# A change to a kernel

A Trainium2 kernel in raw Bass. Each change is traced through the code before it is run; then its result is given, and at the end why.

## The inputs

From the reference program:

~~~python
D_MODEL = 1024
BATCH = 1
SEQ = 512
DEPTH = 2
HEAD_DIM = 64
ROPE_DIMS = HEAD_DIM // 4
ROPE_THETA = 500000.0
Q_BLOCK = 128
CONV_W = 3
CONV_WIDTH = 512
DIFF_HEADS = 4
DIFF_V_DIM = 2 * HEAD_DIM
NSA_HEADS = 8
NSA_GROUPS = 2
NSA_HPG = NSA_HEADS // NSA_GROUPS
CMP_BLOCK = 32
CMP_STRIDE = 16
SEL_BLOCK = 64
SEL_TOPK = 16
N_LOCAL_SEL = 2
WINDOW = 512
PHI_HIDDEN = 128
BRANCH_WIDTH = 512
N_BRANCHES = 3
D_FF = 2816
ALPHA = (2 * DEPTH) ** 0.25
BETA = (8 * DEPTH) ** -0.25
LN_EPS = 1e-5
NEG = -1e30
BIG = 1e30
COL_SIZES = (CONV_WIDTH, CONV_WIDTH, CONV_WIDTH,
             DIFF_HEADS * 2 * HEAD_DIM, DIFF_HEADS * 2 * HEAD_DIM, DIFF_HEADS * DIFF_V_DIM,
             NSA_HEADS * HEAD_DIM, 6 * NSA_GROUPS * HEAD_DIM, N_BRANCHES * NSA_HEADS,
             N_BRANCHES * D_MODEL)
D_IN = sum(COL_SIZES)
SPLIT_POINTS = tuple(int(c) for c in np.cumsum(COL_SIZES)[:-1])
N_MIXERS = 2
N_A_LAYERS = (DEPTH + 1) // 2
N_B_LAYERS = DEPTH // 2
RMS_EPS = 1e-6
def setup_inputs(seed=0):
    out = dict(first_inputs(seed))
    for name, value in second_inputs(seed + 1).items():
        if name != "x":
            out[name + "_2"] = value
    return out
def setup_inputs(seed=0):
    import zlib
    import numpy as np
    out = dict(_drawn_inputs(seed))
    spreads = {}
    factors = {'diff_lambda': 2.957,
     'diff_subln': 6.569,
     'ffn_conv_b': 3.234,
     'a_gate_b_2': 8.0,
     'b_w1_2': 8.0,
     'b_w2_2': 8.0,
     'b_a0_2': 3.055,
     'b_a1_2': 3.023,
     'b_a2_2': 3.154,
     'b_gn_b_2': 8.0,
     'nsa_cmp_pos': 4.416,
     'a_conv_b_2': 3.256,
     'a_b_out_2': 3.48}
    for name, (base, spread) in spreads.items():
        noise = np.random.default_rng([zlib.crc32(name.encode()), seed]).standard_normal(out[name].shape)
        drawn = base * np.exp(spread * noise) if base else spread * noise
        out[name] = __import__('jax').numpy.asarray(drawn.astype(out[name].dtype))
    for name, factor in factors.items():
        out[name] = (out[name] * factor).astype(out[name].dtype)
    return out
~~~

## The kernel

This version passes the check below. Parts that the changes do not touch are left out, as marked.

~~~python
import concourse.bass as bass
from concourse import mybir
from concourse.alu_op_type import AluOpType as ALU
from contextlib import ExitStack
import math
import numpy as np
F32 = mybir.dt.float32
F32R = mybir.dt.float32r
ACT = mybir.ActivationFunctionType
AXX = mybir.AxisListType.X
P = 128
S = 512
D = 1024
KT = D // P
ST = S // P
DEPTH = 2
HD = 64
# ... lines 18 to 29 left out
RING = 4
CHUNK = 8 * P
# ... lines 32 to 73 left out
RC = S // P
QU = 4
CH = 64
NC = S // CH
RU = NC * KT // QU
U_WO = 3
SUB = 32
# ... lines 81 to 88 left out
C_TAIL = B_MFF + 2 * (C_HUP + C_HDN)
# ... lines 90 to 97 left out
B_R = B_V + KT
B_RWO = B_R + KT
B_TAIL1 = B_RWO + C_RWO
N_CHUNKS = B_TAIL1 + C_TAIL
SPLIT_RUNS = ((B_LRU, C_LRU_IN), (B_LRU_OUT, C_LRU_OUT + C_TAIL), (B_RWO, C_RWO + C_TAIL))
# ... lines 103 to 120 left out
for _name, _n in (("mask1", 2 * CH), ("mask2", 2 * CH), ("upper", SUB), ("lower", SUB), ("reset", S), ("ones", P), ("sel", NHR + 30)):
# ... lines 122 to 152 left out
def build(nc, a, out, stop=None):
    ctx = ExitStack()
    with ctx:
# ... lines 156 to 167 left out
        def over(name, first, n, dt=F32):
            return nc.alloc_sbuf_tensor_at(name, [P, n, S], dt, offset=arena_base + first * S * 4)[:]
        ring, RL = both("ring", [P, RING, CHUNK])
# ... lines 171 to 174 left out
        Z = over("Z", 16, 28)
        PROB, PT = Z[:, 0:8, :], Z[:, 8:12, :]
        Y, YL = over("Y", 44, 12), over("Y_lo", 44, 12, F32R)
# ... lines 178 to 190 left out
        RS = sb("RS", [P, S])
# ... lines 192 to 205 left out
        MEMT, CST2T, RELU = over("MEM", 64, 4), over("CST2", 68, 4), over("RELU", 68, 4)
# ... lines 207 to 210 left out
        SOLVE_TMP = nc.alloc_sbuf_tensor_at("SOLVE_TMP", [P, 2 * P], F32, offset=const_base)
        GSIG = sb("GSIG", [P, ST, 3, NH])
        CST = sb("CST", [P, NCST])
# ... lines 214 to 229 left out
        landed = [sem(f"landed{j}") for j in range(RING)]
        used = sem("used")
# ... lines 232 to 283 left out
        MID = CST[:, lane0:lane0 + 3 * KT * NC].rearrange("p (a n c) -> p a n c", a=3, n=KT)
        MN = MEMT.rearrange("p t n -> p (t n)").rearrange("p (k s) -> p k s", k=KT)
        CST2 = CST2T.rearrange("p t n -> p (t n)")
# ... lines 287 to 298 left out
        TURNING = [t.rearrange("p n s -> p (n s)").rearrange("p (l i c x) -> p l i c x", l=2, i=2, c=NC)
                   for t in (Y[:, 0:KT, :], Z[:, 8:16, :], Z[:, 16:24, :], YL[:, 0:KT, :])]
        BH, KH, VH, OUT_LOW = [[t[:, n // QU, n % 2, :, n % QU // 2 * CH:n % QU // 2 * CH + CH] for n in range(KT)] for t in TURNING]
        def by_chunk(x):
            return x.rearrange("p (c t) -> p c t", c=NC)
# ... lines 304 to 309 left out
        STAGE = Y[:, 11, :].rearrange("p (i c h t) -> p i c h t", i=2, c=RC, h=2)
        SOLVE = Z[:, 24:28, :].rearrange("p k s -> p (k s)").rearrange("p (i s t) -> p i s t", i=2, s=SUB)
        DIAG = [t.rearrange("p (e n t) -> p e n t", e=2, n=KT)[:, e]
                for t in (VSGF[:, 0:S], VSGF[:, S:2 * S], LEF[:, 0:S], LEF[:, S:2 * S]) for e in range(2)]
        BLOCKS = [Y[:, 8, i * QU * SUB:(i + 1) * QU * SUB].rearrange("p (q t) -> p q t", q=QU) for i in range(4)]
        ZI = CSF[:, 2 * QU * HD:2 * QU * HD + QU * SUB].rearrange("p (q t) -> p q t", q=QU)
        XT0 = CSF[:, 2 * QU * HD + QU * SUB:3 * QU * HD + QU * SUB]
        PU = RS[:].rearrange("p (a q i) -> p a q i", a=2, q=QU)
# ... lines 318 to 320 left out
        TMP = [RS[:], over("TMP", 72, 1)[:, 0, :]]
        LANES = []
        for L in range(2):
            if L == 0:
                g1, g2, bktok, vtok, xt = Y[:, 11, :], TMP[1], Y[:, 9, :], SOLVE_TMP[:, 0:QU * HD], XT0
            else:
                g1, g2, bktok, vtok, xt = Z[:, 24, :], Z[:, 25, :], Z[:, 26, :], Z[:, 27, 0:QU * HD], Z[:, 27, QU * HD:2 * QU * HD]
            LANES.append(dict(
                g1=g1.rearrange("p (q a t) -> p q a t", q=QU, a=2), g2=g2.rearrange("p (q a t) -> p q a t", q=QU, a=2),
                bktok=bktok.rearrange("p (a i e c) -> p a i e c", a=2, i=QU // 2, e=2),
                vtok=vtok.rearrange("p (i e c) -> p i e c", i=QU // 2, e=2), xt=xt.rearrange("p (q t) -> p q t", q=QU),
# ... lines 332 to 337 left out
        TOK_BK, TOK_V, KEY = twin(0, 0, 2 * P), ps[:, 0, 2 * P:4 * P], twin(0, 0, 2 * P)
        DECAY, BELOW, OFF = twin(2, 0, 2 * P), ps[:, 2, 3 * P:4 * P], ps[:, 2, 2 * P:3 * P]
        RIGHT, SOL, NEXT, OUTP = twin(4, 0, P), twin(4, P, 2 * P), twin(4, 2 * P, 3 * P), twin(6, 0, P)
# ... lines 341 to 347 left out
        def cst2(name, i=0, n=None):
            c, m = C2COL[name]
            return CST2[:, c + i:c + (m if n is None else i + n)]
# ... lines 351 to 376 left out
        lru_ea = sem("lru_ea")
        lru_m = sem("lru_m")
        scaled = sem("scaled")
        mq = sem("mq")
        mv = sem("mv")
        m_sc, m_max, m_exp, m_p, m_tr, m_pt, m_o = [sem(f"m_{k}") for k in ("sc", "max", "exp", "p", "tr", "pt", "o")]
        src_hi, src_lo = sem("src_hi"), sem("src_lo")
        mem_hi, mem_lo = sem("mem_hi"), sem("mem_lo")
        mup_r = sem("mup_r")
        mup = sem("mup")
        mix = sem("mix")
        rkv = sem("rkv")
        lora = sem("lora")
        lw = sem("lw")
        la = sem("la")
        kk = {k: sem(f"kk_{k}") for k in ("sum", "root", "cast", "done")}
        cum = sem("cum")
        rw = {k: sem(f"rw_{k}") for k in (
            "lora_a", "g2", "exp", "hat", "gram", "ext", "cut", "out0", "out1", "in", "solved", "back", "diag", "r", "prod", "bonus", "bv", "bias",
# ... lines 396 to 402 stand in the diff
        @block.sync
        def _(sp):
            for j in range(RING):
                sp.dma_start(ring[:, j, :], a["weights"][j]).then_inc(landed[j], 16)
                if j < 2:
                    for h in (2 * j, 2 * j + 1):
                        two = slice(2 * h, 2 * h + 2)
# ... lines 410 to 420 stand in the diff
                sp.dma_start(out[:, n:n + 2, :], X[:, n:n + 2, :]).then_inc(out_done, 16)
            sp.wait_ge(out_done, KT // 2 * 16)
        @block.tensor
        def _(pe):
            mm = nc.tensor.matmul
            def arrived(quad, j):
                pe.wait_ge(landed[j], quad * 16 + 16)
            def three(o, lh, ll, rh, rl, start, stop):
                mm(o, lh, rh, start=start, stop=False)
                mm(o, ll, rh, start=False, stop=False)
                return mm(o, lh, rl, start=False, stop=stop)
            def warm(bank, n, t=CST):
                for _ in range(n):
                    mm(ps[:, bank, :], cst("mean"), t[:, 0:S], start=True, stop=True)
            def tile(t, k):
                return t[k] if isinstance(t, list) else t[:, k, :]
            def w(j, k):
                return ring[:, j, k * P:k * P + P]
            def wh(j, k):
# ... lines 440 to 573 left out
            for l in range(DEPTH):
# ... lines 575 to 581 left out
                with pe.Fori(1, Z_DQ // RING) as i:
# ... lines 583 to 605 left out
                warm(7, 2)
# ... lines 607 to 693 left out
                warm(6, 2)
                spread(l, 0)
                warm(7, 2)
                first_quad(W0 + n_split(B_UP), 0, XH, XL, x1, l * KT, 1, (up_c, l * C_UP))
                with pe.Fori(1, C_UP // RING) as i:
# ... lines 699 to 721 left out
                warm(6, 2)
                spread(l, 1)
                warm(7, 2)
# ... lines 725 to 744 left out
            def gemm(first, tiles, hi, lo, free, base, src, bank=0, event=None, before=None, skewed=False, second=None, third=None, lanes=RING - 1, late=None):
# ... lines 746 to 768 left out
                if tiles > done * RING:
                    with pe.Fori(done, tiles // RING) as i:
# ... lines 771 to 773 left out
            def tail(l):
# ... lines 775 to 791 left out
                warm(0, 2)
# ... lines 793 to 827 left out
                warm(4, 2)
# ... lines 829 to 838 left out
                warm(1, 1)
                rms_spread(4 + 6 * l)
                warm(2, 3)
                for h in range(2):
                    U = B + B_MFF + h * (C_HUP + C_HDN)
                    gemm(U, C_HUP, AH, NL, mup_r, l * F2T + h * HALF, SRC[f"up{l}"] if h == 0 else None, 4, 5 + 6 * l if h == 0 else None)
                    with pe.Fori(0, 2) as i:
# ... lines 846 to 856 left out
                if l == 1:
                    warm(6, 3)
# ... lines 859 to 880 left out
            warm(3, 3)
# ... lines 882 to 907 left out
            def head_cast(bank, n):
                for b in range(ST):
                    for e in range(2):
                        own = b * 32 + 2 * n + e
                        ins = mm(ps[e * HD:e * HD + HD, bank, b * P:b * P + P], cst("ident")[:, own:own + 1].to_broadcast([P, HD]), ROWS,
# ... lines 913 to 928 left out
            for k in range(KT):
                ins = mm(ps[0:HD, 4, :], ring[:, 0, k * HD:k * HD + HD], MIX[1][k], start=(k == 0), stop=(k == KT - 1))
            ins.then_inc(lora, 1)
            pe.wait_ge(mix, 3 * KT)
            for k in range(KT):
                ins = mm(ps[HD:P, 5, :], ring[:, 0, 512 + k * HD:512 + k * HD + HD], MIX[0][k], start=(k == 0), stop=(k == KT - 1))
# ... lines 935 to 947 left out
            def lora_tiles(first, end):
                for n in range(first, end):
# ... lines 950 to 952 left out
                    mm(ps[:, 1 + n % 3, :], ring[0:HD, 2, n * P:n * P + P], TW, start=True, stop=True).then_inc(lora, 1)
                    ins = mm(ps[:, 4 + n % 3, :], ring[HD:P, 2, n * P:n * P + P], TA_, start=True, stop=True)
                    ins.then_inc(rw["lora_a"] if n < KT - 1 else used, 1)
            def value_tile(n, first=0, end=KT):
                c = B_V + n
                if first == 0:
                    pe.wait_ge(rkv, KT + n + 1)
                    arrived(c // RING, c % RING)
                for k in range(first, end):
                    ins = mm(ps[:, c % 4, :], w(c % RING, k), MIX[0][k], start=(k == 0), stop=(k == KT - 1))
                if end == KT:
                    ins.then_inc(used, 1)
                return ins
            lora_tiles(0, 3)
            pe.wait_ge(mix, 5 * KT)
            value_tile(0, 0, 3)
            lora_tiles(3, 5)
            value_tile(0, 3, 5)
            lora_tiles(5, KT)
            pe.wait_ge(rw["g2"], 1)
            value_tile(0, 5, 6).then_inc(used, 1)
            value_tile(0, 6)
            pe.wait_ge(lw, KT)
            pe.wait_ge(la, 3 + KT)
            pe.wait_ge(kk["root"], 2)
            def kk_cast(n):
                if n >= 2:
                    pe.wait_ge(kk["done"], n - 1)
                head_cast(4 + n % 2, n).then_inc(kk["cast"], 1)
            def diagonal_grams(n):
                pe.wait_ge(rw["hat"], n + 1)
                if n >= 1:
                    pe.wait_ge(rw["ext"], n)
                for c in range(NC):
                    own, t = slice(c % 2 * HD, c % 2 * HD + HD), slice(c * CH, c * CH + CH)
                    for h in range(2):
                        rows = slice(h * HD, h * HD + HD)
                        ins = mm(ps[own, 6 + h, t], BH[n][rows, c, :], AR[rows, 1, n, t], start=True, stop=True)
                ins.then_inc(rw["gram"], 1)
            kk_cast(0)
            kk_cast(1)
            value_tile(1)
            kk_cast(2)
# ... lines 996 to 1010 stand in the diff
            kk_cast(7)
            value_tile(5, 4)
            value_tile(6, 0, 4)
            diagonal_grams(5)
            value_tile(6, 4)
            diagonal_grams(6)
            value_tile(7)
            diagonal_grams(7)
            pe.wait_ge(mix, 6 * KT)
            def bonus(n):
                pe.wait_ge(rw["prod"], n + 1)
                if n >= 2:
                    pe.wait_ge(rw["bv"], n - 1)
                mm(ps[:, 4 + n % 2, :], cst2("ones"), TMP[n % 2], start=True, stop=True).then_inc(rw["bonus"], 1)
            for n in range(KT):
                c = B_R + n
                if n < RING:
                    pe.wait_ge(rkv, 2 * KT + n + 1)
                else:
                    pe.wait_ge(rw["r"], n - RING + 1)
                arrived(c // RING, c % RING)
                for k in range(KT):
                    ins = mm(ps[:, c % 4, :], w(c % RING, k), MIX[1][k], start=(k == 0), stop=(k == KT - 1))
# ... lines 1034 to 1043 stand in the diff
            def heads(first=0, end=QU // 2):
                for i in range(first, end):
                    for e, b in ((0, 0), (1, 1), (1, 0), (0, 1)):
                        yield i, e, b, slice(e * HD, e * HD + HD), slice(b * HD, b * HD + HD)
            def turn_tokens(u):
                B, n0, t, c = unit(u)
                for i in range(QU // 2):
                    x = slice(i * P, i * P + P)
                    for src, dst in zip(TURNING, (TOK_BK[:, 0, x], TOK_BK[:, 1, x], TOK_V[:, x])):
                        ins = nc.tensor.transpose(dst, src[:, u % 2, i, c, :], cst("ident"))
                ins.then_inc(rw["tr"], 1)
            def grams(src, u, dst):
                B, n0, t, c = unit(u)
                for i, e, b, rows, own in heads():
                    n = n0 + 2 * b + i
                    ins = mm(dst[own, e, i * 2 * CH:i * 2 * CH + 2 * CH].rearrange("p (a t) -> p a t", a=2), src[n][rows, c, :],
                             AR[rows, :, n, t], start=True, stop=True)
                return ins
            def decay_grams(u):
                if u >= 3:
                    pe.wait_ge(rw["out"], u - 2)
                grams(BH, u, DECAY).then_inc(rw["g1"], 1)
            def key_grams(u):
                pe.wait_ge(rw["tok"], u + 1)
                grams(KH, u, KEY).then_inc(rw["g2g"], 1)
            def blocks_below(u):
                B, n0, t, c = unit(u)
                pe.wait_ge(rw["g1m"], u + 1)
# ... lines 1072 to 1078 stand in the diff
                B, n0, t, c = unit(u)
                pe.wait_ge(rw["xd"], u + 1)
                pe.wait_ge(rw["zc"], u + 1)
                for q in range(QU):
                    for b in (0, HD):
                        ins = mm(OFF[b:b + SUB, q * SUB:q * SUB + SUB], ZI[b + SUB:b + HD, q, :],
                                 B["xd"][b + SUB:b + HD, q, :], start=True, stop=True)
                ins.then_inc(rw["xt1"], 1)
            def key_parts(u):
                B, n0, t, c = unit(u)
                pe.wait_ge(rw["g2m"], u + 1)
                pe.wait_ge(rw["yc"], u)
                for a, dst in ((1, RIGHT), (0, OUTP)):
                    for i, e, b, rows, own in heads():
                        ins = mm(dst[own, e, i * HD:i * HD + HD], B["g2"][own, 2 * e + i, a, :], B["vtok"][own, i, e, :],
                                 start=(i == 0), stop=False)
                ins.then_inc(rw["kp"], 1)
            def state_parts(u):
                B, n0, t, c = unit(u)
                pe.wait_ge(rw["kp"], u + 1)
                if c >= 1:
                    pe.wait_ge(rw["sh"], u - 1)
                for i, e, b, rows, own in heads():
                    mm(RIGHT[own, e, i * HD:i * HD + HD], AR[rows, 1, n0 + 2 * b + i, t], B["sh"][rows, 2 * b + i, :], start=False,
                       stop=(i == QU // 2 - 1))
                for i, e, b, rows, own in heads():
                    ins = mm(OUTP[own, e, i * HD:i * HD + HD], AR[rows, 0, n0 + 2 * b + i, t], B["sh"][rows, 2 * b + i, :],
                             start=False, stop=False)
                ins.then_inc(rw["p"], 1)
            def solution(u):
                B, n0, t, c = unit(u)
                pe.wait_ge(rw["xt1c"], u + 1)
# ... lines 1111 to 1117 stand in the diff
                pe.wait_ge(rw["utc"], u + 1)
                for i, e, b, rows, own in heads():
                    ins = mm(OUTP[own, e, i * HD:i * HD + HD], B["g1"][own, 2 * e + i, 0, :], PU[own, 1, 2 * e + i, :], start=False,
                             stop=(i == QU // 2 - 1))
                ins.then_inc(rw["y"], 1)
                if c < NC - 1:
                    for pair in (0, 1):
                        for i, e, b, rows, own in heads(pair, pair + 1):
                            mm(NEXT[rows, b, i * HD:i * HD + HD], B["bktok"][own, 0, i, e, :], PU[own, 1, 2 * e + i, :], start=True, stop=False)
                        for i, e, b, rows, own in heads(pair, pair + 1):
                            ins = mm(NEXT[rows, b, i * HD:i * HD + HD], B["bktok"][own, 1, i, e, :], B["vtok"][own, i, e, :], start=False, stop=True)
                    ins.then_inc(rw["s"], 1)
            def turn_output(u):
                pe.wait_ge(rw["yn"], u + 1)
                TURNED = turned_at(u)[0]
                for i in range(QU // 2):
                    ins = nc.tensor.transpose(TURNED[:, i::QU // 2, :], YTOK[u % 2][:, 2 * i:2 * i + 2, :].rearrange("p e x -> p (e x)"), cst("ident"))
                ins.then_inc(rw["yt"], 1)
            def gate(u):
                B, n0, t, c = unit(u)
                GATED = turned_at(u)[1]
                if u >= 1:
# ... lines 1140 to 1152 stand in the diff
                state_parts(u)
                if after:
                    turn_tokens(u + 1)
                solution(u)
                if after:
                    decay_grams(u + 1)
                outputs(u)
                if after:
                    blocks_below(u + 1)
                    key_grams(u + 1)
                    inverse(u + 1)
                if u >= 1:
                    gate(u - 1)
                    turn_output(u - 1)
                if after:
                    key_parts(u + 1)
            pe.wait_ge(rw["yc"], RU - 1)
            warm(0, 2)
            def last_turned():
                gate(RU - 1)
                turn_output(RU - 1)
                warm(6, 2)
            gemm(B_RWO, C_RWO, AH, OUT_LOW, t_ready, 32, SRC["rwo"], before=(QU, last_turned), skewed=True,
# ... lines 1176 to 1179 left out
        def _(act):
            av = nc.scalar.activation
            def round_chunk(quad, j):
                act.wait_ge(landed[j], quad * 16 + 16)
                av(RH[:, j, :], ring[:, j, :], ACT.Copy).then_inc(w_hi, 1)
            def ahead(quad, j, end=None):
                if end is None or quad * RING + j + 3 < end:
# ... lines 1187 to 1241 left out
            for l in range(DEPTH):
# ... lines 1243 to 1265 left out
                with act.Fori(1, Z_DQ // RING) as i:
                    for j in range(RING):
                        act.wait_ge(used, C + i * RING + (j + 1))
                        ahead(Q + i, j)
                        av(Z[:, bass.ds(i * RING + j, 1), :], ps[:, j:j + 1, :], ACT.Copy).then_inc(zc, 1)
# ... lines 1271 to 1386 left out
                def up(i, first):
                    for e in range(2):
                        act.wait_ge(up_h, l * FT + i * 2 + (e + 1))
                        for v in range(2):
# ... lines 1391 to 1395 left out
                            av(T1[:, j, :], ps[:, j, :], ACT.Identity, bias=PAR[:, bass.ds(f + PCOL["up_b"][0], 1)],
                               scale=PAR[:, bass.ds(f + (PCOL["up_w"][0] + 2 * 2 * FT), 1)]).then_inc(up_a, 1)
# ... lines 1398 to 1400 left out
                with act.Fori(1, C_UP // RING) as i:
# ... lines 1402 to 1419 left out
            def split_in(residual, gain, first=0, end=KT + 1):
                for n in range(first, end):
# ... lines 1422 to 1446 left out
            def copies(first, tiles, dst, at, done, func=ACT.Copy, cols=S, bias=None, bank=0, split=True, end=None):
                def quad(i):
                    for j in range(RING):
                        act.wait_ge(used, i * RING + (first + j + 1))
                        if split:
                            ahead(i + first // RING, j, end)
                        kw = {} if bias is None else {"bias": PAR2[:, bass.ds(i * RING + (bias + j), 1)]}
                        av(dst[:, bass.ds(i * RING + (at + j), 1), :], ps[:, bank + j:bank + j + 1, 0:cols], func, **kw).then_inc(done, 1)
                with act.Fori(0, tiles // RING - (end is not None)) as i:
                    quad(i)
                if end is not None:
# ... lines 1458 to 1462 left out
            def tail(l):
# ... lines 1464 to 1522 left out
                for h in range(2):
                    U = B + B_MFF + h * (C_HUP + C_HDN)
                    def up_squares(i, *tiles):
                        for j in tiles:
                            act.wait_ge(mup_r, i * RING + (4 + l * F2T + h * HALF + j + 1))
                            t = bass.ds(i * RING + j, 1) if h else slice(i * RING + j, i * RING + j + 1)
# ... lines 1529 to 1539 left out
                    else:
                        with act.Fori(0, C_HUP // RING) as i:
# ... lines 1542 to 1630 left out
            act.dma_start(CST2[:, 0:NCST2], a["cst2"]).then_inc(cst2_in, 16)
# ... lines 1632 to 1643 left out
            act.wait_ge(landed[3], B_LORA // RING * 16 + 16)
            av(G2W, ring[:, 3, :], ACT.Copy).then_inc(rw["g2"], 1)
# ... lines 1646 to 1665 left out
                av(MID[:, 0, n, :], MID[:, 0, n, :], ACT.Exp, scale=K0)
                av(MID[:, 1:3, n, :], MID[:, 1:3, n, :], ACT.Exp, scale=-K0)
                av(VH[n], by_chunk(N[:, n, :]), ACT.Exp, scale=K0)
                av(N[:, n, :], N[:, n, :], ACT.Exp, scale=-K0)
                if n >= 2:
                    act.wait_ge(rw["hat"], n - 1)
                av(by_chunk(Y[:, 8 + n % 2, :]), BH[n], ACT.Identity, scale=par2("k_a", n, 1), bias=GB[:, n:n + 1]).then_inc(rw["exp"], 1)
            def values(n):
                act.wait_ge(used, B_V + n + 1)
                act.wait_ge(rw["hat"], n + 1)
                av(VH[n], by_chunk(ps[:, (B_V + n) % 4, :]), ACT.Copy).then_inc(rkv, 1)
            def diagonal(n):
                act.wait_ge(rw["gram"], n + 1)
                if n >= 2:
                    act.wait_ge(rw[f"out{n % 2}"], n // 2 * 16)
                for h in range(2):
                    for b in range(P // SUB):
                        rows = slice(b * SUB, b * SUB + SUB)
                        ins = av(STAGE[rows, n % 2, :, h, :], ps[rows, 6 + h, :].rearrange("p (c t) -> p c t", c=RC)[:, :, rows], ACT.Copy)
# ... lines 1685 to 1691 stand in the diff
                for j in range(2):
# ... lines 1693 to 1699 stand in the diff
                values(n)
                if n + 4 < KT:
                    exps(n + 4)
                diagonal(n)
                if n == 3:
                    solve_in(0)
            act.wait_ge(rw["in"], RC * 16)
            solve_in(1)
            def solved(i):
# ... lines 1709 to 1732 stand in the diff
            def tokens_copied(u):
                B, n0, t = unit(u)
                act.wait_ge(rw["tr"], u + 1)
                av(B["bktok"].rearrange("p a i e c -> p a (i e c)"), TOK_BK, ACT.Copy)
                av(B["vtok"].rearrange("p i e c -> p (i e c)"), TOK_V, ACT.Copy).then_inc(rw["tok"], 1)
            def below_copied(u):
                B, n0, t = unit(u)
                act.wait_ge(rw["z"], u + 1)
                av(ZI.rearrange("p q j -> p (q j)"), BELOW, ACT.Copy).then_inc(rw["zc"], 1)
            def inverse_copied(u):
                B, n0, t = unit(u)
                act.wait_ge(rw["xt1"], u + 1)
                x = OFF.rearrange("p (q j) -> p q j", q=QU)
                for b in (0, HD):
                    ins = av(B["xt"][b:b + SUB, :, SUB:HD], x[b:b + SUB], ACT.Copy)
                ins.then_inc(rw["xt1c"], 1)
            def right_copied(u):
                B, n0, t = unit(u)
                act.wait_ge(rw["p"], u + 1)
                av(PU[:, 0].rearrange("p (b q) i -> p b (q i)", b=2), RIGHT, ACT.Copy).then_inc(rw["pt"], 1)
            def solution_copied(u):
                B, n0, t = unit(u)
                act.wait_ge(rw["ut"], u + 1)
                av(PU[:, 1].rearrange("p (b q) i -> p b (q i)", b=2), SOL, ACT.Copy).then_inc(rw["utc"], 1)
            def output_copied(u):
                B, n0, t = unit(u)
                act.wait_ge(rw["y"], u + 1)
                av(YTOK[u % 2].rearrange("p (i e) x -> p e i x", e=2), OUTP.rearrange("p e (i x) -> p e i x", i=2), ACT.Copy).then_inc(rw["yc"], 1)
            def output_squared(u):
                act.wait_ge(rw["center"], u + 1)
                av(YSQ, YTOK[u % 2], ACT.Square).then_inc(rw["sq"], 1)
            def output_root(u):
                act.wait_ge(rw["var"], u + 1)
                av(GN3, GN2, ACT.Sqrt, bias=par2("gn_eps"), scale=1.0 / HD).then_inc(rw["root"], 1)
            def output_high(u):
                B, n0, t = unit(u)
                act.wait_ge(rw["out"], u + 1)
                ins = av(four_heads(AH[:, n0:n0 + QU, t]), out_of(0, u % 2, u // 2), ACT.Copy)
                if u < 2 * (NC - 1):
                    ins.then_inc(rw["hi"], 1)
                else:
                    ins.then_inc(src_hi, QU)
            tokens_copied(0)
            below_copied(0)
            inverse_copied(0)
            for u in range(RU):
                after = u + 1 < RU
                right_copied(u)
                if u >= 1:
                    output_squared(u - 1)
                solution_copied(u)
                if u >= 1:
                    output_root(u - 1)
                if after:
                    tokens_copied(u + 1)
                if u in (1, 2):
                    bias(2 * u + 2)
                    bias(2 * u + 3)
                if U_WO <= u < U_WO + RING - 1:
                    round_chunk(B_RWO // RING, u - U_WO)
                output_copied(u)
                if after:
                    below_copied(u + 1)
                if u >= 2:
                    output_high(u - 2)
                if after:
                    inverse_copied(u + 1)
# ... lines 1800 to 1803 left out
            last_slot(B_RWO // RING)
            act.dma_start(MK, D3).then_inc(keys_moved, 16)
            av(MNH, MN, ACT.Copy).then_inc(mem_hi, 1)
            out_tiles(B_RWO, 8, gain(1, 1))
# ... lines 1808 to 1810 left out
        def _(dve):
# ... lines 1812 to 1939 left out
            for l in range(DEPTH):
# ... lines 1941 to 2098 left out
                with dve.Fori(0, C_UP // RING) as i:
                    for e in range(2):
                        for b in range(2):
# ... lines 2102 to 2104 left out
                            for k in (1, 0):
                                y = T1[:, j, 2 - k:S]
                                ins = stt(y, ps[:, j, 0:S - 2 + k], PAR[:, bass.ds(f + (PCOL["up_w"][0] + k * 2 * FT), 1)], y, ALU.mult, ALU.add)
# ... lines 2108 to 2112 left out
                        t = bass.ds(i * 2 + e, 1)
# ... lines 2114 to 2169 left out
            def remainders(lo, whole, base, first=0, end=KT):
                for n in range(first, end):
# ... lines 2172 to 2175 left out
            def tail(l):
# ... lines 2177 to 2205 left out
                for h in range(2):
                    U = B + B_MFF + h * (C_HUP + C_HDN)
                    def up(i, bank):
                        for j in range(RING):
                            dve.wait_ge(used, i * RING + (U + j + 1))
                            stt(RELU[:, j, :], ps[:, bank + j, :], 0.0, RS[:], ALU.max, ALU.mult).then_inc(mup_r, 1)
                            t = bass.ds(i * RING + j, 1) if h else slice(i * RING + j, i * RING + j + 1)
# ... lines 2213 to 2217 left out
                    else:
                        with dve.Fori(0, C_HUP // RING) as i:
# ... lines 2220 to 2352 left out
            def decay(n):
# ... lines 2354 to 2357 left out
                t4 = t.rearrange("p (c t) -> p c t", c=NC)
                v.tensor_copy(MID[:, 0:2, n, :], t4[:, :, CH // 2 - 1].unsqueeze(1).to_broadcast([P, 2, NC]))
                tt(MID[:, 2, n, :], t4[:, :, CH - 1], t4[:, :, CH // 2 - 1], ALU.subtract)
                tt(N[:, n, :].rearrange("p (c t) -> p c t", c=NC), t4, t4[:, :, CH // 2 - 1:CH // 2].to_broadcast([P, NC, CH]),
# ... lines 2362 to 2368 left out
            for n in range(KT):
# ... lines 2370 to 2380 left out
                a4, e4 = [x.rearrange("p (c t) -> p c t", c=NC) for x in (a, N[:, n, :])]
                stt(a4[:, :, 1:CH], a4[:, :, 1:CH], -1.0, e4[:, :, 0:CH - 1], ALU.mult, ALU.mult)
                stt(a4[:, :, 0], a4[:, :, 0], -1.0, MID[:, 0, n, :], ALU.mult, ALU.mult)
                tt(b, b, VH[n], ALU.mult).then_inc(rw["hat"], 1)
            def r_hat(n):
# ... lines 2386 to 2388 left out
                if n >= 2:
                    dve.wait_ge(rw["bonus"], n - 1)
                stt(by_chunk(TMP[n % 2]), by_chunk(AR[:, 0, n, :]), par2("r_k", n, 1), KH[n], ALU.mult, ALU.mult).then_inc(rw["prod"], 1)
            def bonus_value(n):
                dve.wait_ge(rkv, 4 + KT + n + 1)
                dve.wait_ge(rw["bonus"], n + 1)
                tt(by_chunk(N[:, n, :]), VH[n], by_chunk(ps[:, 4 + n % 2, :]), ALU.mult).then_inc(rw["bv"], 1)
            def solve(i, first, end):
                m = SOLVE[:, i]
                for s in range(first, end):
                    if s == 0:
                        v.memset(m.rearrange("p s t -> p (s t)")[:, ::SUB + 1], 1.0)
                        dve.drain()
                    rows, cols = SUB - 1 - s, s + 1
                    t = SOLVE_TMP[:, 0:rows * cols].rearrange("p (t r) -> p t r", t=rows)
                    tt(t, m[:, s, s + 1:SUB].unsqueeze(2).to_broadcast([P, rows, cols]),
                       m[:, s, 0:cols].unsqueeze(1).to_broadcast([P, rows, cols]), ALU.mult)
                    dve.drain()
                    ins = tt(m[:, s + 1:SUB, 0:cols], m[:, s + 1:SUB, 0:cols], t, ALU.add)
                    if s == SUB - 2:
                        ins.then_inc(rw["solved"], 1)
                    else:
                        dve.drain()
            dve.wait_ge(rw["in"], RC * 16)
            solve(0, 0, SUB - 1)
            for n in range(KT):
                r_hat(n)
                if n >= 2:
                    bonus_value(n - 2)
# ... lines 2418 to 2425 stand in the diff
            def masked(u, src, ready, mask, dst, done):
                B, n0, t, c = unit(u)
                dve.wait_ge(rw[ready], u + 1)
                m = cst2(mask).unsqueeze(1).to_broadcast([P, QU, 2 * CH]).rearrange("p (b q) x -> p b q x", b=2)
                tt(B[dst].rearrange("p (b q) a t -> p b q (a t)", b=2), src.rearrange("p b (q x) -> p b q x", q=2), m, ALU.mult).then_inc(rw[done], 1)
            def blocks_turned(u):
                B, n0, t, c = unit(u)
                dve.wait_ge(rw["x0"], u + 1)
                if u >= 2:
                    dve.wait_ge(rw["xt1"], u - 1)
                    dve.wait_ge(rw["xtd"], u - 1)
                v.transpose(B["xd"].rearrange("p q t -> p (q t)"), B["x0"].rearrange("p q t -> p (q t)")).then_inc(rw["xd"], 1)
            def per_head(t):
                return t.unsqueeze(2).to_broadcast([P, QU, HD])
            def centered(u):
                y = YTOK[u % 2]
                dve.wait_ge(rw["yc"], u + 1)
                v.tensor_reduce(GN1, y, AXX, ALU.add)
                dve.drain()
# ... lines 2445 to 2454 left out
            def gated(u):
# ... lines 2456 to 2460 left out
                tt(out, y, four_heads(par2("gn_g", n0, QU).unsqueeze(2).to_broadcast([P, QU, CH])), ALU.mult)
                dve.drain()
                tt(out, out, four_heads(N[:, n0:n0 + QU, t]), ALU.add)
                dve.drain()
                tt(out, out, g, ALU.mult).then_inc(rw["out"], 1)
            def output_low(u):
                B, n0, t, c = unit(u)
                if c < NC - 1:
                    dve.wait_ge(rw["hi"], u + 1)
                else:
                    dve.wait_ge(src_hi, HI0 + SRC["rwo"] + n0 + QU)
                ins = tt(out_of(3, u % 2, c), out_of(0, u % 2, c), four_heads(XHF[:, n0:n0 + QU, t]), ALU.subtract)
                if c == NC - 1:
                    ins.then_inc(src_lo, QU)
            def state(u):
                B, n0, t, c = unit(u)
                dve.wait_ge(rw["s"], u + 1)
                st = STATE[:, n0:n0 + QU, :]
                tt(st.rearrange("p (b q) i -> p b q i", b=2), NEXT.rearrange("p b (q i) -> p b q i", q=2),
# ... lines 2480 to 2489 stand in the diff
                if u >= 2:
                    gated(u - 2)
                if u >= 1:
                    variance(u - 1)
                if u + 2 < RU:
                    blocks_turned(u + 2)
                if after:
                    if u == 0:
                        dve.wait_ge(rw["back"], 32)
                    masked(u + 1, DECAY, "g1", "mask1", "g1", "g1m")
                if u >= 1:
                    normed(u - 1)
                if u < 2 * (NC - 1):
                    state(u)
                if after:
                    masked(u + 1, KEY, "g2g", "mask2", "g2", "g2m")
                if u >= 2:
                    output_low(u - 2)
                if after:
                    centered(u)
                if U_WO <= u < U_WO + RING - 1:
                    dve.wait_ge(w_hi, n_split(B_RWO) + u - U_WO + 1)
                    tt(RL[:, u - U_WO, :], ring[:, u - U_WO, :], RH[:, u - U_WO, :].bitcast(F32), ALU.subtract).then_inc(w_lo, 1)
# ... lines 2513 to 2523 left out
        def _(pool):
            def remainder(split, j):
                pool.wait_ge(w_hi, split + 1)
                nc.gpsimd.tensor_tensor(RL[:, j, :], ring[:, j, :], RH[:, j, :].bitcast(F32), ALU.subtract).then_inc(w_lo, 1)
            def remainders(split, quads):
                with pool.Fori(0, quads) as i:
# ... lines 2530 to 2540 left out
            for n in range(KT):
                pool.wait_ge(rw["ext"], n + 1)
                d = STAGE[:, n % 2].rearrange("p c h t -> p (c h) t")
                nc.gpsimd.tensor_tensor(d, d, cst2("upper").unsqueeze(1).to_broadcast([P, 2 * RC, SUB]), ALU.mult).then_inc(rw["cut"], 1)
# ... lines 2545 to 2547 left out
            for u in range(RU):
                B, c, n0 = LANES[u % 2], u // 2, QU * (u % 2)
                if u < 2:
                    pool.wait_ge(rw["diag"], 2 * NC * 16 * (u + 1))
# ... lines 2552 to 2554 left out
                nc.gpsimd.tensor_tensor(B["x0"], DIAG[c][:, n0:n0 + QU, :], cst2("lower").unsqueeze(1).to_broadcast([P, QU, SUB]),
                                        ALU.mult).then_inc(rw["x0"], 1)
                pool.wait_ge(rw["xd"], u + 1)
                if u < 2:
                    if u == 0:
                        pool.wait_ge(rw["r"], KT)
                    for b in (0, HD):
                        nc.gpsimd.memset(B["xt"][b + SUB:b + HD, :, 0:SUB], 0.0)
# ... lines 2563 to 2565 left out
                for b in range(P // SUB):
                    rows, at = slice(b * SUB, b * SUB + SUB), b % 2 * SUB
                    ins = nc.gpsimd.tensor_copy(B["xt"][rows, :, at:at + SUB], B["xd"][rows])
# ... lines 2569 to 2634 left out
        first, second = rows(kv[:, D:])
# ... lines 2636 to 2657 left out
def second_constants():
# ... lines 2659 to 2661 left out
    b, t = np.arange(SUB)[None], np.arange(CH)[None]
    part = {
        "mask1": np.concatenate([r % CH <= t, np.ones((P, CH))], axis=1), "mask2": np.concatenate([r % CH <= t, r % CH < t], axis=1),
        "upper": r % SUB < b, "lower": r % SUB >= b, "reset": np.tile((np.arange(S) % CH != 0)[None], (P, 1)),
# ... lines 2666 to 2689 left out
def kernel(**inputs):
# ... lines 2691 to 2694 left out
    arrays = {
        "x": i["x"][0].T.reshape(KT, P, S).transpose(1, 0, 2),
        "weights": np.concatenate([first_weights(i, l) for l in range(DEPTH)] + [second_weights(i)]),
# ... lines 2698 to 2702 left out
    aps = {k: nc.dram_tensor(f"in_{k}", v.shape, F32, kind="ExternalInput").ap() for k, v in arrays.items()}
    out = nc.dram_tensor("out_x", (P, KT, S), F32, kind="ExternalOutput").ap()
# ... lines 2705 to 2707 left out
~~~

## The check

Each version is built for the chip and then run in the instruction-level simulator with its race detector on. The run must end, and the outputs must be finite and agree with the reference within bounds. A version can fail by a data race, a semaphore race, a deadlock, NaN or inf, wrong values, a read of memory that it has not written, or a refusal by the build. The simulator fills memory that was never written with NaN and refuses most reads of bytes that still belong to an earlier tile.

## Change 1, to the kernel above

~~~diff
--- before.py
+++ after.py
@@ -396,7 +396,7 @@
             "tr", "tok", "g1", "g1m", "x0", "xd", "xtd", "g2g", "g2m", "z", "zc", "xt1", "xt1c", "sh", "p", "pt", "ut", "utc",
             "kp",
             "y", "yc", "center", "sq", "var", "root", "yn", "yt", "out", "hi", "s")}
-        D1 = nc.dram_tensor("diag_in", (2, QU // 2, RC, 2, 2, P, SUB), F32).ap()
+        D1 = nc.dram_tensor("diag_in", (2, RC, 2, QU // 2, 2, P, SUB), F32).ap()
         D2 = nc.dram_tensor("diag_out", (2, RC, KT // 2, 2, P, SUB), F32).ap()
         D3 = nc.dram_tensor("mem_keys", (P, KT, S2), F32).ap()
         block = ctx.enter_context(nc.Block())
@@ -410,11 +410,20 @@
                         sp.dma_start(X[:, two, :], a["x"][:, two, :]).then_inc(x_in[h], 16)
             sp.dma_start(CST[:], a["cst"]).then_inc(cst_in, 16)
             sp.dma_start(PAR2[:], a["par2"]).then_inc(par2_in, 16)
-            with sp.Fori(1, N_CHUNKS // RING) as q:
-                for j in range(RING):
-                    sp.wait_ge(used, q * RING + (j + 1 - RING))
-                    sp.dma_start(ring[:, j, :], a["weights"][bass.ds(q * RING + j, 1)]
-                                 .rearrange("a p c -> (a p) c")).then_inc(landed[j], 16)
+            def quads(first, end):
+                with sp.Fori(first, end) as q:
+                    for j in range(RING):
+                        sp.wait_ge(used, q * RING + (j + 1 - RING))
+                        sp.dma_start(ring[:, j, :], a["weights"][bass.ds(q * RING + j, 1)]
+                                     .rearrange("a p c -> (a p) c")).then_inc(landed[j], 16)
+            quads(1, B_RWO // RING)
+            sp.wait_ge(rw["diag"], 2 * NC * 16)
+            sp.wait_ge(rw["back"], 32)
+            for c in range(NC):
+                for h in range(2):
+                    sp.dma_start(DIAG[c][h * HD:h * HD + HD, QU:2 * QU, :],
+                                 D2[1, c // 2, :, h, c % 2 * CH:c % 2 * CH + CH].rearrange("n p t -> p n t")).then_inc(rw["diag"], 16)
+            quads(B_RWO // RING, N_CHUNKS // RING)
             for n in range(0, KT, 2):
                 sp.wait_ge(xr2, 6 * KT + n // 2 + 1)
                 sp.wait_ge(in_add, len(IN_AT) + n // 2 + 1)
@@ -996,15 +1005,15 @@
             diagonal_grams(0)
             kk_cast(3)
             value_tile(2)
+            value_tile(3, 0, 4)
             diagonal_grams(1)
             kk_cast(4)
-            value_tile(3, 0, 4)
+            value_tile(3, 4)
+            value_tile(4, 0, 4)
             diagonal_grams(2)
-            value_tile(3, 4)
             kk_cast(5)
-            value_tile(4, 0, 4)
+            value_tile(4, 4)
             diagonal_grams(3)
-            value_tile(4, 4)
             kk_cast(6)
             value_tile(5, 0, 4)
             diagonal_grams(4)
@@ -1034,10 +1043,6 @@
                 ins.then_inc(used, 1)
                 if n >= 2:
                     bonus(n - 2)
-            bonus(KT - 2)
-            bonus(KT - 1)
-            pe.wait_ge(rw["bv"], KT)
-            pe.wait_ge(rw["ext"], KT)
             def unit(u):
                 c, L = u // 2, u % 2
                 return LANES[L], QU * L, slice(c * CH, c * CH + CH), c
@@ -1072,7 +1077,7 @@
                 pe.wait_ge(rw["x0"], u + 1)
                 for q in range(QU):
                     for b in (0, HD):
-                        ins = mm(BELOW[b + SUB:b + HD, q * SUB:q * SUB + SUB], B["g1"][b:b + SUB, 2 * (q % 2) + q // 2, 1, SUB:HD],
+                        ins = mm(BELOW[b + SUB:b + HD, q * SUB:q * SUB + SUB], B["g1"][b:b + SUB, q, 1, SUB:HD],
                                  B["x0"][b:b + SUB, q, :], start=True, stop=True)
                 ins.then_inc(rw["z"], 1)
             def inverse(u):
@@ -1111,7 +1116,7 @@
                 pe.wait_ge(rw["xtd"], u + 1)
                 pe.wait_ge(rw["pt"], u + 1)
                 for i, e, b, rows, own in heads():
-                    ins = mm(SOL[own, e, i * HD:i * HD + HD], B["xt"][own, 2 * i + e, :], PU[own, 0, 2 * e + i, :], start=True, stop=True)
+                    ins = mm(SOL[own, e, i * HD:i * HD + HD], B["xt"][own, 2 * e + i, :], PU[own, 0, 2 * e + i, :], start=True, stop=True)
                 ins.then_inc(rw["ut"], 1)
             def outputs(u):
                 B, n0, t, c = unit(u)
@@ -1140,13 +1145,17 @@
                     pe.wait_ge(rw["out"], u)
                 for q in range(QU):
                     mm(GATED[:, q, :], G2W[:, (n0 + q) * P:(n0 + q) * P + P], TG[:, t], start=True, stop=True)
+            pe.wait_ge(rw["r"], 6)
+            turn_tokens(0)
+            bonus(KT - 2)
             pe.wait_ge(rw["r"], KT)
-            turn_tokens(0)
             decay_grams(0)
-            warm(7, 2, CST2)
+            bonus(KT - 1)
             blocks_below(0)
             key_grams(0)
             inverse(0)
+            pe.wait_ge(rw["bv"], KT)
+            pe.wait_ge(rw["ext"], KT)
             key_parts(0)
             for u in range(RU):
                 after = u + 1 < RU
@@ -1685,7 +1694,7 @@
                 ins.then_inc(rw["ext"], 1)
                 act.wait_ge(rw["cut"], n + 1)
                 g, b, i = n // QU, n % QU // 2, n % 2
-                act.dma_start(D1[g, i, :, :, b].rearrange("c e p t -> p (c e) t"), STAGE[:, n % 2].rearrange("p c e t -> p (c e) t")).then_inc(rw[f"out{n % 2}"], 16)
+                act.dma_start(D1[g, :, :, i, b].rearrange("c e p t -> p (c e) t"), STAGE[:, n % 2].rearrange("p c e t -> p (c e) t")).then_inc(rw[f"out{n % 2}"], 16)
             act.wait_ge(la, 3 + KT)
             act.wait_ge(keys_moved, 16)
             def solve_in(i):
@@ -1693,7 +1702,7 @@
                     act.wait_ge(rw[f"out{j}"], (i + 1) * KT // 4 * 16)
                 for c in range(RC):
                     act.dma_start(SOLVE[c * P // RC:(c + 1) * P // RC, i].rearrange("p s t -> p (s t)"),
-                                  D1[i, :, c].rearrange("i e b (k s) t -> i (e b k) (s t)", k=P // SUB)).then_inc(rw["in"], 16)
+                                  D1[i, c].rearrange("e i b (k s) t -> (e i b k) (s t)", k=P // SUB)).then_inc(rw["in"], 16)
             for n in range(4):
                 exps(n)
             for n in range(KT):
@@ -1709,24 +1718,21 @@
                 act.wait_ge(rw["solved"], i + 1)
                 act.dma_start(D2[i].rearrange("c n h (b s) t -> (c n h b) (s t)", b=P // SUB),
                               SOLVE[:, i].rearrange("p s t -> p (s t)")).then_inc(rw["back"], 16)
-            def diagonals(i):
-                act.wait_ge(rw["back"], 16 * i + 16)
-                if i:
-                    act.wait_ge(rw["diag"], 2 * NC * 16)
+            def diagonals():
+                act.wait_ge(rw["back"], 16)
                 for c in range(NC):
                     for h in range(2):
-                        act.dma_start(DIAG[c][h * HD:h * HD + HD, QU * i:QU * i + QU, :],
-                                      D2[i, c // 2, :, h, c % 2 * CH:c % 2 * CH + CH].rearrange("n p t -> p n t")).then_inc(rw["diag"], 16)
+                        act.dma_start(DIAG[c][h * HD:h * HD + HD, 0:QU, :],
+                                      D2[0, c // 2, :, h, c % 2 * CH:c % 2 * CH + CH].rearrange("n p t -> p n t")).then_inc(rw["diag"], 16)
             def bias(n):
                 act.wait_ge(rw["bv"], n + 1)
                 av(N[:, n, :], N[:, n, :], ACT.Identity, bias=par2("gn_b", n, 1)).then_inc(rw["bias"], 1)
             solved(0)
-            diagonals(0)
+            diagonals()
             av(JUNK[:], par2("rms_eps"), ACT.Sqrt)
             for n in range(4):
                 bias(n)
             solved(1)
-            diagonals(1)
             def unit(u):
                 c, L = u // 2, u % 2
                 return LANES[L], QU * L, slice(c * CH, c * CH + CH)
@@ -2418,8 +2424,6 @@
                 if n == 0:
                     dve.wait_ge(rw["in"], 2 * RC * 16)
                 solve(1, 6 * n, min(6 * n + 6, SUB - 1))
-            bonus_value(KT - 2)
-            bonus_value(KT - 1)
             def unit(u):
                 c, L = u // 2, u % 2
                 return LANES[L], QU * L, slice(c * CH, c * CH + CH), c
@@ -2480,10 +2484,12 @@
                    B["sh"].rearrange("p (b q) i -> p b q i", b=2), ALU.add)
                 dve.drain()
                 tt(B["sh"], st, MID[:, 2, n0:n0 + QU, c:c + 1].to_broadcast([P, QU, HD]), ALU.mult).then_inc(rw["sh"], 1)
+            blocks_turned(0)
+            masked(0, DECAY, "g1", "mask1", "g1", "g1m")
+            bonus_value(KT - 2)
+            bonus_value(KT - 1)
+            masked(0, KEY, "g2g", "mask2", "g2", "g2m")
             tt(MID[:, 2, :, 0:NC - 1], MID[:, 2, :, 0:NC - 1], MID[:, 1, :, 1:NC], ALU.mult)
-            masked(0, DECAY, "g1", "mask1", "g1", "g1m")
-            blocks_turned(0)
-            masked(0, KEY, "g2g", "mask2", "g2", "g2m")
             blocks_turned(1)
             for u in range(RU):
                 after = u + 1 < RU
~~~

### Trace

1. The diff, hunk by hunk.
 - D1: the DRAM shape becomes (g, c, e, i, b, P, SUB).
 - SP: the weight loop is split at `B_RWO // RING`. Between the halves come waits on `diag` 256 and `back` 32, then 16 DMAs D2[1] to DIAG, each adding 16 to `diag`.
 - PE value tiles: `value_tile(3)` and `value_tile(4)` move against the gram and cast steps.
 - PE after R: `bonus(6)`, `bonus(7)` and the `bv`/`ext` waits move later.
 - `blocks_below` and `solution`: head indices of g1 and xt.
 - PE prologue: `turn_tokens(0)` runs at `r` 6, and the warm on bank 7 is removed.
 - ACT: D1 write and read views. `diagonals(1)` is removed, with its waits on `back` 32 and `diag` 256.
 - DVE: the last two bonus values move between the first masks, and `blocks_turned(0)` comes first.

2. Do D1 views and head order agree? `D1[g, :, :, i, b]` is c e p t. The c stride is twice the e stride, so (c e) merges. `D1[i, c]` is e i b P t, contiguous, so each 32-partition group of SOLVE is ordered (e i b k). D2 reads that as (n h b), so n = 2e+i and its h = b. DIAG therefore holds head 2e+i on half b. The pieces x0, xd, ZI and xt carry q = 2e+i. g1 is used as `B["g1"][own, 2 * e + i, ...]`, so index `q` is right, and `B["xt"][own, 2 * e + i, :]` matches. The order closes.

3. Do the moved value tiles block? `value_tile(3)` waits `rkv` 12, which is 4+KT and precedes any V copy by the count `4 + KT + n + 1`. `value_tile(4)` waits 13, meaning `values(0)`, which follows `exps(3)` and needs `hat` 2 at most. kk_cast up to 4 is issued by then. `value_tile(5)` waits 14, meaning `values(1)`, behind `diagonal(0)`, whose gram is already issued. No cycle.

4. Is `turn_tokens(0)` at `r` 6 safe in PSUM? TOK_BK takes banks 0 and 1, TOK_V bank 0. With B_RWO a multiple of 4, as `round_chunk(B_RWO // RING, ...)` uses it, R tiles 4 and 5 lie in banks 0 and 1. `r` 6 covers their reads, as the loop's own `n - RING + 1` wait uses it. Tiles 6 and 7 are in banks 2 and 3, which `decay_grams(0)` writes after `r` 8. The sources BH and KH are covered by `hat`. VH is covered by the R loop's wait `rkv` 2*KT+4 = 20, all eight V copies. Closed.

5. Bonus, banks 4 and 5. `bonus(6)` waits `bv` 5, `bonus(7)` waits `bv` 6; DVE produces 6 inside its loop. `key_parts(0)` writes banks 4 to 7 only after `bv` 8 and `ext` 8. DVE's `masked(0, DECAY)` needs `g1`, which PE gives before `bonus(7)`. `bonus_value(7)` needs `bonus` 8, which PE gives before `blocks_below(0)`. No cycle. Lane 0's g2 is TMP[1], read by `bonus(7)`; `masked(0, KEY)` follows `bonus_value(7)`, so it is ordered. PU in RS is written after `p`, behind `bonus(6)`.

6. Lane 0 vtok is SOLVE_TMP, which DVE's `solve(1, ...)` also uses. Could the earlier transposes let ACT write it too soon? At n=5 the call is solve(1, 30, 31), so s=30 is last and increments `solved`. ACT runs `solved(1)`, with `act.wait_ge(rw["solved"], i + 1)`, before `tokens_copied(0)`. That wait closes it.
 Lane 0 g1 is Y[:, 11], which is STAGE, read by the D1 DMAs. ACT waits `out0`/`out1` in `solve_in(1)`, and DVE waited `in` 2*RC*16 at n=0, before masking.

7. SP: `quads(1, B_RWO // RING)` issues all R weights first. `back` 32 comes from `solved(1)` on ACT, needing `solved` 2 and `bv` 4; neither needs RWO weights. `diag` reaches 256 only from ACT, and SP adds the rest after waiting for 256, so pool's 256 and 512 are unambiguous. No deadlock and no semaphore race.

8. The removed block carried `act.wait_ge(rw["back"], 32)` for i=1. What relied on it on ACT? `solved(1)` issues a DMA reading `SOLVE[:, 1]`. SOLVE is Z[:, 24:28], 2048 columns split in two, so i=1 is Z[:, 26:28]. Lane 1 has `bktok` at Z[:, 26, :] and `vtok` at Z[:, 27, 0:256]. `tokens_copied(1)` on ACT writes both. A DMA issued from ACT finishes asynchronously; the Trainium skill's DMA engines page makes the full completion semaphore the thing that says the transfer is over. So ACT needs a path to `back` 32 before that write.

9. Tracing the path. `tokens_copied(1)` waits `tr` 2 and follows `right_copied(0)` (`p` 1) and `solution_copied(0)` (`ut` 1).
 - `tr` 2: PE `turn_tokens(1)`, after `state_parts(0)`, which waits `kp` 1 only (c is 0).
 - `kp` 1: `key_parts(0)`, waiting `g2m` 1, `yc` 0, `bv` 8, `ext` 8.
 - `g2m` 1: DVE `masked(0, KEY)`. On DVE before it come `blocks_turned(0)` (`x0` 1), `masked(0, DECAY)` and the bonus values. None waits on `back`.
 - `x0` 1: pool u=0, waiting `diag` 256, which is the ACT half and implies `back` 16 only.
 - `ut` 1: `solution(0)`, waiting `xt1c` 1, `xtd` 1, `pt` 1; `xtd` 1 is pool u=0.

10. Who does wait for `back` 32? SP, before the second DIAG loads; pool u=1 through `diag` 512; DVE `blocks_turned(1)` through `x0` 2; and DVE at u=0 with `dve.wait_ge(rw["back"], 32)` before `masked(1, ...)`. All DVE points lie after `masked(0, KEY)`, and no wait of ACT or PE up to `tokens_copied(1)` reaches them. Lane 1 g1/g2 (Z24, Z25) and the xt memset (Z27) are guarded; the ACT copy into Z26 and Z27 is not.
 Some of pool's lines, such as 2552 to 2554 and 2569 on, are left out, but the printed use there is x0 and the copy into `xt` for u=0; nothing printed brings `back` 32 in. RWO loads behind SP's wait reach ACT only at u=3.

11. Remaining places: the MID product moves behind the masks but stays before the first `state` on DVE. ZI and XT0 in CSF are written after `r` 8, pool's own condition. Nothing further.

12. Weighing: layout, PSUM banks and waits elsewhere close. The one open item is the lost ACT wait. The D2 DMA from `solved(1)` reads Z26 and Z27 while `tokens_copied(1)` may overwrite them with nothing between. In time the DMA probably ends earlier, so values may even be right, but no semaphore orders the two. The forecast is that the race detector reports a data race on SOLVE against lane 1's bktok.

Verdict before the run: it fails with a data race (chance of passing: 17 in 100).

### Result

The version failed with a data race.

~~~text
RaceCondition: Single-core race (core 0)
WRITE(Z_54) without proper synchronization with prior op READ(Z_54) that updates rw_back to 32, but this WRITE only waited on rw_back >= 16. The prior op is SDMA packets on HWDGE queue of Activation (qActDynamicHW) engines 0,1,2,3,4,5,6,7,8,9,10,11,12,13,14,15 (#74 on engine 0).
Prior Instruction I-18537 : ACT DMACopy wait:S[rw_solved]>=2 out=[dt.float32@diag_out_set+131072:[[1024, 128], [1, 1024]]] in=[dt.float32@Z_54_set+13312:[[14336, 128], [1, 1024]]] queue=qActDynamicHW mode=Copy oob_is_err=True cce_op=AluOpType.bypass single_packet=False ant_dge_precooked=True  update:S[rw_back]+=16
Current Instruction I-18551 : ACT Activation wait:S[rw_tr]>=2 out=[dt.float32@Z_54_set+13312:[[14336, 128], [1, 512]]] in=[dt.float32@ps_set:[[4096, 128], [512, 2], [1, 256]], 0, 1, 0] func=ActivationFunctionType.Copy 
~~~

## Trying a fix

Steps 8 to 10 found this fault. The prior op, I-18537, is `solved(1)`'s DMA, which raises `rw_back` to 32. The current op, I-18551, waits on `rw_tr` 2 and writes lane 1's `bktok`, `Z[:, 26, :]`, with only `rw_back` 16 known. ACT needs 32 before `tokens_copied(1)`.

~~~diff
--- before.py
+++ after.py
@@ -1739,4 +1739,6 @@
             def tokens_copied(u):
                 B, n0, t = unit(u)
+                if u == 1:
+                    act.wait_ge(rw["back"], 32)
                 act.wait_ge(rw["tr"], u + 1)
                 av(B["bktok"].rearrange("p a i e c -> p a (i e c)"), TOK_BK, ACT.Copy)
~~~

The wait precedes both ACT writes of lane 1, into Z26 and Z27. Its count comes from the two DMAs that ACT issued earlier in `solved(0)` and `solved(1)`, so it adds no cycle, and nothing raises `back` past 32. The mask writes and the lane 1 `xt` writes already lie behind 32. What remains is a second race hidden by the first, perhaps in left-out lines, or a wrong value from the new head order. Chance of passing: 87 in 100.

The patched version passed the check.

The run confirms that the wait for `back` 32 closes the reported race and that the rest of the change passes the check; the patched version was not run on a chip. The patch cures the fault. The wait stands in `tokens_copied` for `u == 1`, ahead of both lane 1 copies, and keeps the whole change, including the loads moved to SP.

## Why change 1 failed

Before the change, `diagonals(1)` on ACT held these lines apart with `act.wait_ge(rw["back"], 16 * i + 16)`, and moving its loads to SP moved that wait as well. The Trainium skill's DMA engines page gives the rule: the full semaphore increment shows that a transfer has finished, and issue order does not. A chip is exposed too: if the copy lands first, D2[1] receives token data in place of solved blocks. Whether timing brings that about is not run.

The trace in hindsight. The forecast was right. Step 8 decided it by asking which ACT write had relied on the removed wait for `back` 32. Steps 9 and 10 then showed that nothing printed before `tokens_copied(1)` on ACT or PE replaces it. Step 10 noted that part of the pool code is left out, and the message settles that doubt. Steps 4 and 5 rest on bank positions from `twin`, whose definition is left out; the patched version passed with them. Step 12's remark that the values may even be right is a guess about timing, not run.

To carry over. When DMA issues move from one engine to another, list the waits that leave with them. Then check every later write into a buffer that the awaited DMA reads, and every later access to what it writes, on the old engine and on any engine ordered through it.
